# A change to a kernel

A Trainium2 kernel in raw Bass. Each change is traced through the code before it is run; then its result is given, and at the end why.

## The inputs

From the reference program:

~~~python
D_MODEL = 1024
BATCH = 1
SEQ = 1024
DEPTH = 1
DEC_BATCH = 1
DEC_SEQ = 32
PAST_LEN = 1024
CHUNK = 64
SSM_WIDTH = D_MODEL // 2
SSM_GROUP_CH = 16
SSM_GROUPS = SSM_WIDTH // SSM_GROUP_CH
SSM_STATE = 64
POOL_WIDTH = D_MODEL // 2
POOL_WINDOWS = (2, 4, 8, 16)
POOL_GROUPS = len(POOL_WINDOWS)
POOL_GROUP_CH = POOL_WIDTH // POOL_GROUPS
POOL_OUT_CH = D_MODEL // POOL_GROUPS
POOL_HIST = max(POOL_WINDOWS) - 1
IN_WIDTH = SSM_WIDTH + POOL_WIDTH + 2 * D_MODEL
D_FF = -(-8 * D_MODEL // (3 * 256)) * 256
RMS_EPS = 1e-6
A_RE_MAX = -1e-4
kernel_name = "s5_pool_gated_hybrid_stream_step"
~~~

The reference program's inputs, by name, type and shape:

~~~text
x_prompt: float32 [1, 1024, 1024]
x_sample: float32 [1, 32, 1024]
state_ssm_re: float32 [1, 1, 32, 64]
state_ssm_im: float32 [1, 1, 32, 64]
state_pool: float32 [1, 1, 15, 512]
g_mix: float32 [1, 1024]
w_in: float32 [1, 1024, 3072]
ssm_a_re: float32 [1, 32, 64]
ssm_a_im: float32 [1, 32, 64]
ssm_log_dt: float32 [1, 32]
ssm_b_re: float32 [1, 32, 64, 16]
ssm_b_im: float32 [1, 32, 64, 16]
ssm_c_re: float32 [1, 32, 16, 64]
ssm_c_im: float32 [1, 32, 16, 64]
ssm_d: float32 [1, 32, 16]
w_glu_a: float32 [1, 512, 1024]
w_glu_b: float32 [1, 512, 1024]
pool_w: float32 [1, 4, 128, 256]
pool_scale: float32 [1, 1024]
w_out: float32 [1, 1024, 1024]
g_ffn: float32 [1, 1024]
w_ffn_gate: float32 [1, 1024, 2816]
w_ffn_up: float32 [1, 1024, 2816]
w_ffn_down: float32 [1, 2816, 1024]
g_final: float32 [1024]
~~~

## The kernel

This version passes the check below. Parts that the changes do not touch are left out, as marked.

~~~python
from contextlib import ExitStack
import numpy as np
import concourse.bass as bass
from concourse import mybir
from concourse.alu_op_type import AluOpType as ALU
F32 = mybir.dt.float32
F32R = mybir.dt.float32r
I32 = mybir.dt.int32
ACT = mybir.ActivationFunctionType
ds = bass.ds
P = 128
D = 1024
SEQ, DEC = 1024, 32
T = SEQ + DEC
KD = D // P
BLK = T // 3
TT = -(-T // P)
W_SSM = W_POOL = D // 2
KS = W_SSM // P
G, H, NS = 32, 16, 64
PAIRS = G // 2
L = 8
NC = T // L
NCP = SEQ // L
NCG = NC + 1
SLOTS = NCG + 1
SEG, STEPS = 8, NCP // 8
WINDOWS = (2, 4, 8, 16)
HIST = 15
FF = 2816
FCH = FF // P // 2
EPS = 1e-6
XT_SLOTS = 4
SLAB = 8 * P
GELU_C = 2.0 * 0.7978845608028654
GELU_S = 0.044715 ** 0.5
TWO_PI = (6.28125, 0.0019350051879882812, 3.019916050561733e-07)
LN2 = (0.693359375, -2.12194440e-4)
EXP_POLY = [1.0 / 5040, 1.0 / 720, 1.0 / 120, 1.0 / 24, 1.0 / 6, 0.5, 1.0]
MAGIC = 12582912.0
S_GATE, T_GATE = 4, 4
S_POOL, T_POOL = 12, 12
S_GLU, T_GLU = 28, 32
S_OUT, T_OUT = 36, 48
S_FFN, T_FFN = 44, 56
S_DOWN, T_DOWN = 48, 60
T_LAST = T_DOWN + 8
HALF = T // 2
HB = HALF // 2
KH = KD // 2
PIECE = KH * P
N_LOOP = (FCH - 3) // 2
B11, T1, T2, B21, T3, B22, T4 = range(7)
S_COPY, P5_COPY, U2_COPY, U3_COPY = 1, 2, 3, 4
C11, C22, C12, C21 = 1, 2, 3, 4
CHUNKS = ((0, 384), (384, 384), (768, 288))
def hybrid_layer(nc, t_in, t_out):
    ctx = ExitStack()
    with ctx:
        def sb(name, shape, dt=F32, stack=ctx):
            return stack.enter_context(nc.sbuf_tensor(name, shape, dt))
        def overlay(*tensors):
            with ExitStack() as stack:
                return [sb(n, s, d, stack) for n, s, d in tensors]
        def sem(name):
            return ctx.enter_context(nc.semaphore(name))
        ident = sb("ident", [P, P])
        ones = sb("ones", [P, P])
        inv_count = sb("inv_count", [P, 4, 16])
        gains = sb("gains", [P, 4, KD])
        stage = sb("stage", [P, 2, SLAB])
        w_hi = sb("w_hi", [P, 2, SLAB], F32R)
        w_lo = sb("w_lo", [P, 2, SLAB], F32R)
        rstd_row = sb("rstd_row", [P, T])
        ss = sb("ss", [P, 4, TT])
        a8pow = sb("a8pow", [P, 2, STEPS, PAIRS])
        neg_a = sb("neg_a", [P, 2, PAIRS])
        pool_hist = sb("pool_hist", [P, 4, HIST])
        d_skip = sb("d_skip", [2 * H, PAIRS])
        eye2 = sb("eye2", [2 * H, H])
        out_state = sb("out_state", [P, 2, 2, PAIRS])
        zeros = sb("zeros", [P, 16])
        state0 = sb("state0", [P, 2, PAIRS])
        head = sb("head", [P, 16])
        base = ExitStack()
        x_hi = sb("x_hi", [P, KD, T], F32R, base)
        x_lo = sb("x_lo", [P, KD, T], F32R, base)
        U, S, TO, CA, W, UT, pl_hi, pl_lo, gate_t = overlay(
            ("U", [P, G, NCG], F32),
            ("S", [P, 2, PAIRS, SLOTS], F32),
            ("TO", [P, G, P], F32),
            ("CA", [P, 2, PAIRS, (L + 1) * H], F32),
            ("W", [P, 2, PAIRS, P], F32),
# ... lines 94 to 97 left out
        _, WT = overlay(("pad1", [P, G * NCG], F32), ("WT", [P, 2, PAIRS, P], F32))
# ... lines 99 to 123 left out
        _, YT = overlay(("pad9", [P, q_space], F32), ("YT", [P, KS, L, NCG], F32))
# ... lines 125 to 143 left out
        _, raw_a = overlay(("pad22", [P, lo_at], F32), ("raw_a", [P, 18, HALF], F32))
        _, low_a = overlay(("pad27", [P, lo_at], F32), ("low_a", [P, 18, HALF], F32R))
# ... lines 146 to 154 left out
        psum = ctx.enter_context(nc.psum_tensor("psum", [P, 8, 512], F32))
        bank_a, bank_b, aux = psum[:, 0:3, :], psum[:, 3:6, :], psum[:, 6:8, :]
        A3, B3 = bank_a[:, :, 0:BLK], bank_b[:, :, 0:BLK]
        def gate_at(n):
            return (gate0, gate1)[n][:, :] if n < 2 else gate_s[:, n % 2, :]
        def at_tile(buf, n):
            return buf[:, n, :] if isinstance(n, int) else buf[:, ds(n, 1), :].rearrange("p a t -> p (a t)")
        def last_bank(i):
            c = CHUNKS[i // KD][1]
            return (bank_a if i % 6 < 3 else bank_b)[:, i % 3, 0:c]
        def chunk(buf, i):
            c0, c = CHUNKS[i // KD]
            return buf[:, i % KD, c0:c0 + c]
        def sq_slot(i):
            b, n = i // KD, i % KD
            j = n - 3 if n > 5 else (5 * b + n - 1) % 3
            return sq_five[:, j, 0:CHUNKS[b][1]]
        def sq_adds(b):
            return KD - 1 + 5 * b
        def halves(buf_a, buf_b, j):
            if j == T4:
                return [(buf_a[:, 16:18, :], 0), (buf_b[:, 8:10, :], 2)]
            if j in (T3, B22):
                return [(buf_b[:, 4 * (j - T3):4 * (j - T3) + 4, :], 0)]
            return [(buf_a[:, 4 * j:4 * j + 4, :], 0)]
        def op_tile(j, k):
            ap, k0 = [h for h in halves(low_a, low_b, j) if h[1] <= k][-1]
            return op_hi[:, 4 * j + k, :], ap[:, k - k0, :]
        def raw_tile(j, k):
            ap, k0 = [h for h in halves(raw_a, raw_b, j) if h[1] <= k][-1]
            return ap[:, k - k0, :]
        def couple(q):
            return psum[:, 2 * q:2 * q + 2, 0:HB]
        def b2(ap):
            return ap.rearrange("p (b t) -> p b t", b=2)
# ... lines 190 to 196 left out
        def raw_piece(st, m, h):
            return pairs_at[st][:, m, h * PIECE:(h + 1) * PIECE]
        def product_raw(st, i):
            return (raw_piece(st, 0, 0), sum1[:, :], sum2, raw_piece(st, 0, 1), raw_piece(st, 0, 0), raw_piece(st, 0, 1),
                    raw_piece(st, 1, 1))[i]
        def quarter(q):
            return {C11: (0, 0), C12: (0, 1), C21: (1, 0), C22: (1, 1)}[q]
        def at_quarter(buf, q):
            m, h = quarter(q)
            return buf[:, m, h * HALF:(h + 1) * HALF]
        def fb(i, par):
            return 36 * i + (14 + 18 * par)
        def pb(i, par):
            return 44 * i + (14 + 22 * par)
        def gate_pair(i, par):
            return 4 * i + (2 + 2 * par)
        FB_END, PB_END = fb(N_LOOP, 0), pb(N_LOOP, 0)
        UP_END = 2 * FCH - 3
        def b3(ap):
            return ap.rearrange("p (b t) -> p b t", b=3)
# ... lines 217 to 246 left out
        ss_turned, hg_hi_ready, hg_lo_ready, sq_ready, sq_used = (
            sem("ss_turned"), sem("hg_hi_ready"), sem("hg_lo_ready"), sem("sq_ready"), sem("sq_used"))
        fs_ready, fh_ready, f_hi_ready, f_lo_ready = (
            sem("fs_ready"), sem("fh_ready"), sem("f_hi_ready"), sem("f_lo_ready"))
        norm_ready, t1_ready, t2_ready, t3_ready, t4_ready = (
            sem("norm_ready"), sem("t1_ready"), sem("t2_ready"), sem("t3_ready"), sem("t4_ready"))
        op_hi_ready, op_lo_ready = sem("op_hi_ready"), sem("op_lo_ready")
        pair_in, sums_ready = [sem("pair_in0"), sem("pair_in1")], sem("sums_ready")
        piece_hi, piece_lo = sem("piece_hi"), sem("piece_lo")
# ... lines 256 to 270 left out
        u_dram = nc.dram_tensor("u_scratch", [W_SSM, L, NCG], F32).ap()
        y_dram = nc.dram_tensor("y_scratch", [W_SSM, L, NCG], F32).ap()
        gate_dram = nc.dram_tensor("gate_scratch", [D, T], F32).ap()
        mp_dram = nc.dram_tensor("mp_scratch", [D, T], F32).ap()
        x_p, x_s = t_in["x_prompt"][0], t_in["x_sample"][0]
        def tok(tt):
            return min(P, T - tt * P)
        def slab3(slot):
            return stage[:, slot, :].rearrange("p (k n) -> p k n", n=P)
        def spill_mp(sp, g):
            for r in range(2):
                n = 2 * g + r
                sp.wait_ge(evac_done, T_POOL + 5 * g + 4 + r)
                sp.dma_start(mp_dram[n * P:(n + 1) * P, :], gate_t[:, r, :]).then_inc(mp_out[r], 16)
        block = ctx.enter_context(nc.Block())
        @block.sync
        def _(sp):
            def slab(s, slot, pieces):
                if not (isinstance(s, int) and s < 2):
                    sp.wait_ge(lo_ready, s - 1)
                for i, (dst, src) in enumerate(pieces):
                    sp.dma_start(dst, src).then_inc(stage_in[slot], 16)
            def load_xs(k):
                sp.dma_start(xs[:, k, :], xT[k * P:(k + 1) * P, :]).then_inc(xs_in[k], 16)
# ... lines 295 to 323 left out
            def gate_slab(n):
                c0 = 2 * W_SSM + n * P
                slab(S_GATE + n, n % 2, [(slab3(n % 2), w_in[:, :, c0:c0 + P])])
            def spill_gate(n):
                sp.wait_ge(gs_sig, n + 1)
                sp.dma_start(gate_dram[n * P:(n + 1) * P, :], gate_at(n)).then_inc(gate_out[n % 2], 16)
# ... lines 330 to 358 left out
            def pool_slab(g, i):
                c0 = W_SSM + g * P if i == 0 else 2 * W_SSM + D + (2 * g + i - 1) * P
                slab(S_POOL + 4 * g + i, i % 2, [(slab3(i % 2), w_in[:, :, c0:c0 + P])])
            def pool_w_slab(g):
                slab(S_POOL + 4 * g + 3, 1, [(stage[:, 1, 0:2 * P], pool_w[g])])
            def glu_slab(n):
                half = slab3(n % 2)
                slab(S_GLU + n, n % 2, [(half[:, 0:4], w_a[:, :, n * P:(n + 1) * P]),
                                        (half[:, 4:8], w_b[:, :, n * P:(n + 1) * P])])
# ... lines 368 to 414 left out
            def load_pair(st, w, f):
                for m in range(2):
                    sp.dma_start(pairs_at[st][:, m, :].rearrange("p (k n) -> p k n", n=P),
                                 w[:, :, ds(f * P + m * P, P)]).then_inc(pair_in[st], 16)
            def load_down(st, f):
                for r in range(2):
                    sp.dma_start(pairs_at[st][:, r, :].rearrange("p (k n) -> p k n", n=4 * P),
                                 w_d[:, ds(f, 2), r * 4 * P:(r + 1) * 4 * P]).then_inc(pair_in[st], 16)
# ... lines 423 to 457 left out
        def _(pe):
# ... lines 459 to 472 left out
            ALL = [(k * P, k) for k in range(KD)]
# ... lines 474 to 526 left out
            def pool_group(g):
                s0, t0 = 4 * g + S_POOL, 5 * g + T_POOL
                odd, even = (bank_b, bank_a) if g % 2 else (bank_a, bank_b)
                pe.wait_ge(lo_ready, s0 + 1)
                tile(t0, odd, 0, ALL, x_hi, x_lo)
                pe.wait_ge(lo_ready, s0 + 2)
                tile(t0 + 1, even, 1, ALL, x_hi, x_lo)
                pe.wait_ge(lo_ready, s0 + 3)
                tile(t0 + 2, odd, 0, ALL, x_hi, x_lo)
                pe.wait_ge(lo_ready, s0 + 4)
                pe.wait_ge(pooled_lo, g + 1)
                hi, lo = pl_hi[:, :].unsqueeze(1), pl_lo[:, :].unsqueeze(1)
                tile(t0 + 3, even, 1, [(0, 0)], hi, lo)
                tile(t0 + 4, odd, 1, [(P, 0)], hi, lo)
            def turn_v():
                pe.wait_ge(u_in, 16 * L)
# ... lines 543 to 607 left out
            for r, banks in enumerate((bank_a, bank_b)):
                pe.wait_ge(lo_ready, S_FFN + 3 + r)
                tile(T_FFN + 2 + r, banks, r, ALL, hg_hi, hg_lo)
            def down_first(n, r):
                if n % 4 == 0 and r == 0:
                    pe.wait_ge(lo_ready, S_DOWN + 1 + n // 4)
                if r == 0:
                    pe.wait_ge(evac_done, T_DOWN + n - 1)
                col = (4 * r + n % 4) * P
                for step, (w, x) in enumerate(((w_hi, f_hi), (w_hi, f_lo), (w_lo, f_hi))):
                    for b in range(3):
                        mm = pe.matmul((bank_b if n % 2 else bank_a)[:, b, 0:BLK], w[:, n // 4, col:col + P],
                                       x[:, r, b * BLK:(b + 1) * BLK], start=(r == 0 and step == 0),
                                       stop=(r == 1 and step == 2))
                if r:
                    mm.then_inc(tile_done, 1)
            def product(j, slot, q, first):
                out = couple(q)
                for k in range(KH):
                    hi, lo = op_tile(j, k)
                    for step, (w, x) in enumerate(((w_hi4, hi), (w_hi4, lo), (w_lo4, hi))):
                        for b in range(2):
                            mm = pe.matmul(out[:, b, :], w[:, slot, k * P:(k + 1) * P], x[:, b * HB:(b + 1) * HB],
                                           start=(first and k == 0 and step == 0), stop=(k == KH - 1 and step == 2),
                                           skip_group_check=True)
                mm.then_inc(prod_done, 1)
            def pair(p, f, s0, banks, free, fresh=False):
                qa, qb, qc = banks
                for i, j in enumerate((B11, T1, T2, B21, T3, B22, T4)):
                    if i in free:
                        pe.wait_ge(*free[i])
                    pe.wait_ge(piece_lo, f + i + 1)
                    if fresh:
                        pe.wait_ge(op_lo_ready, i + 1)
                    if i == 2:
                        pe.wait_ge(copied, 4 * p + S_COPY)
                    if i == 4:
                        pe.wait_ge(copied, 4 * p + U2_COPY)
                    if i == 6:
                        pe.wait_ge(copied, 4 * p + U3_COPY)
                    product(j, (s0 + i) % 4, (qb, qc, qb, qa, qb, qc, qb)[i], i in (0, 1, 3))
            def down(p, f, s0, d, n):
                if n == 0:
                    pe.wait_ge(c_taken, 4 * p + C11)
                elif n == 1:
                    pe.wait_ge(c_taken, 4 * p + C21)
                else:
                    pe.wait_ge(down_added, 8 * d + (n - 1))
                if n % 4 == 0:
                    pe.wait_ge(piece_lo, f + n // 2 + 2)
                for r in range(2):
                    slot = (s0 + 2 * (n // 4) + r) % 4
                    for step, (w, x) in enumerate(((w_hi4, f_hi), (w_hi4, f_lo), (w_lo4, f_hi))):
                        for b in range(3):
                            mm = pe.matmul((bank_b if n % 2 else bank_a)[:, b, 0:BLK], w[:, slot, (n % 4) * P:(n % 4 + 1) * P],
                                           x[:, r, b * BLK:(b + 1) * BLK], start=(r == 0 and step == 0),
                                           stop=(r == 1 and step == 2))
                mm.then_inc(prod_done, 1)
            pe.wait_ge(f_lo_ready, 1)
            for n in range(2):
                down_first(n, 0)
            pe.wait_ge(f_lo_ready, 2)
            for n in range(2):
                down_first(n, 1)
            for n in range(2, KD):
                for r in range(2):
                    down_first(n, r)
# ... lines 675 to 743 left out
        def _(act):
# ... lines 745 to 749 left out
            def landed(s):
                return 16 * (s // 2 + 1) + (64 if s >= S_OUT else 16 * ((s - S_GLU) // 2 + 1) if s >= S_GLU else 0)
            def half(s, h):
                act.wait_ge((second_in if h else stage_in)[s], 16)
                cols = slice(h * SLAB // 2, (h + 1) * SLAB // 2)
                act.activation(w_hi[:, s, cols], stage[:, s, cols], ACT.Copy).then_inc(hi_ready if h else first_half, 1)
            def take_hi(k):
                act.wait_ge(xs_in[k], 16)
                act.activation(x_hi[:, k, :], xs[:, k, :], ACT.Copy, scale=gains[:, 0, k:k + 1]).then_inc(x_hi_ready, 1)
            def square(tt):
                act.wait_ge(x_in[tt], 16)
                row = x_t[0:tok(tt), tt % XT_SLOTS, :]
                act.activation(row, row, ACT.Square, accum_out=ss[0:tok(tt), 0, tt:tt + 1]).then_inc(x_squared, 1)
# ... lines 763 to 795 left out
            def root(n):
                act.wait_ge(ms_ready, n)
                act.activation(ss[:, 1, :], ss[:, 0, :], ACT.Sqrt).then_inc(root_ready, 1)
# ... lines 799 to 804 left out
            def gate(n):
                act.wait_ge(evac_done, T_GATE + n + 1)
                act.activation(gate_at(n), gate_at(n), ACT.Sigmoid).then_inc(gs_sig, 1)
            def split_gate(n):
                split(S_GATE + n, n % 2, landed(S_GATE + n), T_GATE + n - 1)
# ... lines 810 to 825 left out
            def sigmoid_p(g, r):
                act.wait_ge(evac_done, 5 * g + T_POOL + 2 + r)
                act.activation(gate_t[:, r, :], gate_t[:, r, :], ACT.Sigmoid).then_inc(gp_sig, 1)
            act.wait_ge(gate_out[1], 16)
# ... lines 830 to 839 left out
            for n in (6, 7):
                split(S_POOL + n - (KD - 2), n % 2, landed(S_POOL + n - (KD - 2)), T_POOL + n - (KD - 1))
                gate(n)
            def stack_states():
# ... lines 844 to 856 left out
            def gelu(pair):
                for n in pair:
                    act.wait_ge(yt_in[n], 16)
                    if n >= 2:
                        act.wait_ge(y_val, n - 1)
                    act.activation(ge_a[:, n % 2, :], YT[:, n].rearrange("p j c -> p (j c)"), ACT.Square,
                                   scale=GELU_S).then_inc(y_sq, 1)
                for n in pair:
                    act.wait_ge(y_arg, n + 1)
                    act.activation(ge_b[:, n % 2, :], ge_a[:, n % 2, :], ACT.Sigmoid, scale=GELU_C).then_inc(y_sig, 1)
                for n in pair:
                    act.wait_ge(y_val, n + 1)
                    act.activation(y_hi[:, n, :], ge_c[:, n % 2, :], ACT.Copy).then_inc(y_hi_ready, 1)
# ... lines 870 to 875 left out
            for g in range(4):
                s0, t0 = 4 * g + S_POOL, 5 * g + T_POOL
                split(s0 + 2, 0, landed(s0 + 2), t0 + 1)
                if g == 1:
                    stack_states()
# ... lines 881 to 883 left out
                act.dma_start(t_out["pool"][:, 1, g, :], UP[:, T + HIST:T + 2 * HIST]).then_inc(pool_out, 16)
                split(s0 + 3, 1, landed(s0 + 3), t0 + 2, cols=2 * P)
                sigmoid_p(g, 0)
                if g == 2:
                    gelu((0, 1))
                split(s0 + 4, 0, landed(s0 + 4), t0 + 3)
                sigmoid_p(g, 1)
                split(s0 + 5, 1, landed(s0 + 5), t0 + 5)
                if g == 1:
                    take_y()
# ... lines 894 to 900 left out
            def squares(n, i0, src):
                if n >= 3:
                    act.wait_ge(sq_used, i0 + n - 2)
                act.activation(sq[:, n % 2, :] if n else sq_sum[:, :], src, ACT.Square).then_inc(sq_ready, 1)
# ... lines 905 to 909 left out
            def sig_f(t_gate):
                act.wait_ge(evac_done, t_gate + 1)
                act.activation(f_s[:, :], f_g[:, :], ACT.Sigmoid).then_inc(fs_ready, 1)
            def hi_f(r, count, to=f_hi):
                act.wait_ge(fh_ready, count)
                act.activation(to[:, r, :], f_h[:, :], ACT.Copy).then_inc(f_hi_ready, 1)
# ... lines 916 to 923 left out
            hi_f(1, 2)
            def op_high(j):
                if j in (B11, B21, B22):
                    act.wait_ge(norm_ready, {B11: KD // 2, B21: KD, B22: KD}[j])
                else:
                    act.wait_ge(*{T1: (t1_ready, 1), T2: (t2_ready, 1), T3: (t3_ready, 1), T4: (t4_ready, 2)}[j])
                for raw, k in halves(raw_a, raw_b, j):
                    ins = act.activation(op_hi[:, 4 * j + k:4 * j + k + raw.shape[1], :], raw, ACT.Copy)
                ins.then_inc(op_hi_ready, 1)
            def high(st, i, slot, done, sums=None, arrived=None):
                if arrived is not None:
# ... lines 935 to 939 left out
            SUMS = {1: 1, 2: 2, 4: 3, 5: 4}
            def pair_high(st, i, slot, done, p, arrived=None):
                high(st, i, slot, done, 4 * p + SUMS[i] if i in SUMS else None, arrived)
            def down_high(st, j, slot, done, arrived=None):
                if arrived is not None:
                    act.wait_ge(pair_in[st], arrived)
                act.wait_ge(prod_done, done)
                act.activation(w_hi4[:, slot % 4, :], raw_piece(st, j // 2, j % 2), ACT.Copy).then_inc(piece_hi, 1)
            def keep(to, q, done):
                act.wait_ge(prod_done, done)
                act.activation(b2(to), couple(q), ACT.Copy).then_inc(copied, 1)
            def sig_q(q, c, p):
                act.wait_ge(c_taken, 4 * p + q)
                act.wait_ge(sig_used, 4 * c + (q - 1))
                act.activation(part_g, at_quarter(gs, q), ACT.Sigmoid).then_inc(sig_ready, 1)
            def hi_q(q, c, p, to=f_hi):
                if q == C21:
                    act.wait_ge(c_taken, 4 * p + C21)
                else:
                    act.wait_ge(q_ready, 3 * c + q)
                act.activation(at_quarter(to, q), at_quarter(gs, q), ACT.Copy).then_inc(q_hi, 1)
            def gate_first(p, f0, st, s0, b, banks):
                qa, qb, qc = banks
                keep(part_s, qb, b + 1)
                pair_high(st, 4, s0 + 4, (prod_done, b + 1), p)
                keep(part_5, qc, b + 2)
                pair_high(st, 5, s0 + 5, (prod_done, b + 2), p)
                keep(part_u, qb, b + 3)
                pair_high(st, 6, s0 + 6, (prod_done, b + 3), p)
            def keep_gate_u3(p, qb, b):
                act.wait_ge(c_taken, 4 * p + C11)
                keep(part_s, qb, b + 5)
            def up_first(p, st, s0, b, banks, c):
                gate_first(p, None, st, s0, b, banks)
            act.wait_ge(tile_done, T_FFN + 4)
            op_high(B11)
            op_high(T1)
            pair_high(1, 0, 0, (tile_done, T_DOWN + 4), 0, 32)
            pair_high(1, 1, 1, (tile_done, T_DOWN + 4), 0)
            for j in (T2, B21, T3, B22):
                op_high(j)
            pair_high(1, 2, 2, (tile_done, T_DOWN + 8), 0)
            pair_high(1, 3, 3, (tile_done, T_DOWN + 8), 0)
            op_high(T4)
            gate_first(0, 0, 1, 0, 0, (1, 3, 0))
            pair_high(0, 0, 3, (prod_done, 4), 1, 32)
            keep_gate_u3(0, 3, 0)
            sig_q(C11, 0, 0)
            pair_high(0, 1, 4, (prod_done, 5), 1)
            sig_q(C22, 0, 0)
            pair_high(0, 2, 5, (prod_done, 6), 1)
            pair_high(0, 3, 6, (prod_done, 7), 1)
            sig_q(C12, 0, 0)
            sig_q(C21, 0, 0)
            def up_phase(p, st, s0, b, banks, c, coming, to=f_hi):
                qa, qb, qc = banks
                gate_first(p, None, st, s0, b, banks)
                coming(0)
                hi_q(C11, c, p, to)
                act.wait_ge(sig_used, 4 * c + 4)
                keep(part_g, qb, b + 5)
                coming(1)
                hi_q(C22, c, p, to)
                coming(2)
                hi_q(C12, c, p, to)
                coming(3)
                hi_q(C21, c, p, to)
            up_phase(1, 0, 3, 7, (0, 1, 3), 0,
                     lambda j: pair_high(1, j, 14 + j, (prod_done, 11 + j), 2, None if j else 64))
            with act.Fori(0, N_LOOP) as i:
                for par in range(2):
                    p, s0, b = gate_pair(i, par), (14 + 18 * par) % 4, pb(i, par)
                    c = 2 * i + (1 + par)
                    st = 1 - par
# ... lines 1014 to 1049 left out
            def chunk_root(b):
                act.wait_ge(ms_ready, 3 + b)
                cols = slice(3 * b, 3 * b + 3)
                act.activation(ss[:, 1, cols], ss[:, 0, cols], ACT.Sqrt).then_inc(root_ready, 1)
# ... lines 1054 to 1064 left out
                    chunk_root(b - 1)
            chunk_root(2)
        @block.gpsimd
        def _(pool):
            def lo(s, slot, cols=SLAB, hi=w_hi, to=w_lo):
                pool.wait_ge(hi_ready, s + 1)
                pool.tensor_tensor(to[:, slot, 0:cols], stage[:, slot, 0:cols], hi[:, slot, 0:cols],
                                   ALU.subtract).then_inc(lo_ready, 1)
            for s in range(8):
                lo(s, s % 2)
            pool.wait_ge(wt_ready, 1)
            pool.wait_ge(gate_out[0], 16)
            pool.memset(TO[:, :, :], 0.0).then_inc(to_zero, 1)
            for s in range(8, S_GLU):
                lo(s, s % 2, 2 * P if s >= S_POOL and s % 4 == 3 else SLAB)
            with pool.Fori(0, (S_OUT + 2 - S_GLU) // 2) as i:
                for r in range(2):
                    lo(2 * i + (S_GLU + r), r)
            for n in range(KD):
                lo(S_OUT + n + 2, n % 2)
                if n:
                    pool.wait_ge(sq_ready, n + 1)
                    if n >= 2:
                        pool.wait_ge(sq_used, n - 1)
                    pool.tensor_tensor(sq_sum[:, :], sq_sum[:, :], sq[:, n % 2, :], ALU.add).then_inc(sq_used, 1)
            for s in range(S_FFN + 2, S_DOWN + 2):
                lo(s, s % 2)
            def t_sum(j, a, b, ready):
                for (out, k), in zip(halves(raw_a, raw_b, j)):
                    n = out.shape[1]
                    ins = pool.tensor_tensor(out, halves(raw_a, raw_b, a)[0][0][:, k:k + n, :],
                                             halves(raw_a, raw_b, b)[0][0][:, k:k + n, :], ALU.subtract)
                    ins.then_inc(ready, 1)
            pool.wait_ge(t1_ready, 1)
            pool.wait_ge(norm_ready, KD)
            t_sum(T3, B22, T3, t3_ready)
            pool.wait_ge(t2_ready, 1)
            t_sum(T4, B21, T2, t4_ready)
            def low(st, i, slot, count):
                pool.wait_ge(piece_hi, count)
                pool.tensor_tensor(w_lo4[:, slot % 4, :], product_raw(st, i), w_hi4[:, slot % 4, :],
                                   ALU.subtract).then_inc(piece_lo, 1)
            def pair_low(st, s0, f, p, arrived):
                a11, a12, a21, a22 = [raw_piece(st, m, h) for m in range(2) for h in range(2)]
                pool.wait_ge(pair_in[st], arrived)
                pool.tensor_tensor(sum1[:, :], a21, a22, ALU.add).then_inc(sums_ready, 1)
                pool.wait_ge(sums_ready, 4 * p + 1)
                pool.tensor_tensor(sum2, sum1[:, :], a11, ALU.subtract).then_inc(sums_ready, 1)
                low(st, 0, s0, f + 1)
                pool.wait_ge(sums_ready, 4 * p + 2)
                pool.wait_ge(piece_lo, f + 1)
                pool.tensor_tensor(a11, a11, a21, ALU.subtract).then_inc(sums_ready, 1)
                for i in (1, 2, 3):
                    low(st, i, s0 + i, f + i + 1)
                pool.wait_ge(piece_lo, f + 4)
                pool.tensor_tensor(a12, a12, sum2, ALU.subtract).then_inc(sums_ready, 1)
                pool.wait_ge(sums_ready, 4 * p + 4)
                for i in (4, 5, 6):
                    low(st, i, s0 + i, f + i + 1)
                pool.wait_ge(piece_lo, f + 7)
            def down_low(st, s0, f):
                for j in range(4):
                    pool.wait_ge(piece_hi, f + j + 1)
                    pool.tensor_tensor(w_lo4[:, (s0 + j) % 4, :], raw_piece(st, j // 2, j % 2), w_hi4[:, (s0 + j) % 4, :],
                                       ALU.subtract).then_inc(piece_lo, 1)
            pair_low(1, 0, 0, 0, 32)
            pair_low(0, 3, 7, 1, 32)
# ... lines 1132 to 1151 left out
        def _(dve):
            steps = [0]
            def then(ins):
                steps[0] += 1
                ins.then_inc(dve_step, 1)
                dve.wait_ge(dve_step, steps[0])
            def tt_(out, a, b, op):
                return dve.tensor_tensor(out, a, b, op)
            MUL, ADD, SUB = ALU.mult, ALU.add, ALU.subtract
# ... lines 1161 to 1208 left out
            def scale_u(n):
                dve.wait_ge(evac_done, n + 1)
                tt_(UT[:, n, :, :], UT[:, n, :, :], rstd_u[:, :, :], MUL).then_inc(u_scaled, 1)
# ... lines 1212 to 1249 left out
            def bc_h(ap):
                return ap.unsqueeze(2).to_broadcast([P, PAIRS, H])
            dve.wait_ge(bc_in, 32)
            t1, t2 = [tmp_a[:, i * PAIRS * H:(i + 1) * PAIRS * H].rearrange("p (q h) -> p q h", h=H) for i in range(2)]
            cmul(BB[:, 0], BB[:, 1], bc_h(q[13]), bc_h(q[14]), b_raw[:, 0], b_raw[:, 1], t1, t2)
            for comp in range(2):
                for g2 in range(2):
                    half = slice(64 * g2, 64 * g2 + 64)
                    dve.tensor_copy(BD[half, comp, :, 16 * g2:16 * g2 + 16], BB[half, comp])
            def powers(tab, n, t1, t2):
                k = 1
                while k < n:
                    last = [tab[:, c, k - 1, :].unsqueeze(1).to_broadcast([P, k, PAIRS]) for c in range(2)]
                    cmul(tab[:, 0, k:2 * k, :], tab[:, 1, k:2 * k, :], tab[:, 0, 0:k, :], tab[:, 1, 0:k, :],
                         last[0], last[1], t1[:, 0:k, :], t2[:, 0:k, :])
                    k *= 2
            tp1, tp2 = pt[:, 14:22, :], pt[:, 22:30, :]
            powers(PW[:, :, 1:L + 1, :], L, tp1, tp2)
            dve.wait_ge(x_squared, TT)
            inverse_root(1, ss[:, 0, :], diag)
            def scale_all_u():
                take_rows(1, bank_b)
                dve.tensor_copy(rstd_u[:, :, 0:NCP], rstd_row[:, 0:SEQ].rearrange("p (c j) -> p j c", j=L))
                dve.memset(rstd_u[:, :, NCP:NCP + 1], 0.0)
                dve.memset(UT[:, :, :, NCP:NCP + 1], 0.0)
                then(dve.tensor_copy(rstd_u[:, :, NCP + 1:NCG], rstd_row[:, SEQ:T].rearrange("p (c j) -> p j c", j=L)))
                for n in range(KS):
                    scale_u(n)
                dve.wait_ge(u_scaled, KS)
            def gate(n):
                dve.wait_ge(tile_done, T_GATE + n + 1)
                if n >= 2:
                    dve.wait_ge(gate_out[n % 2], 16 * (n // 2))
                tt_(b3(gate_at(n)), bank3(T_GATE + n), b3(rstd_row[:, :]), MUL).then_inc(evac_done, 1)
            def bank3(t):
                return B3 if t % 2 else A3
            def take_pool(g):
                t0 = 5 * g + T_POOL
                banks = bank_b if t0 % 2 else bank_a
                if g == 0:
                    for q in gate_out:
                        dve.wait_ge(q, 16 * 4)
                    dve.wait_ge(inv_in, 64)
                    then(dve.memset(UP[:, 0:HIST], 0.0))
                else:
                    dve.wait_ge(pool_out, 32 * g)
                then(dve.tensor_copy(UP[:, HIST + SEQ:2 * HIST + SEQ], pool_hist[:, g, :]))
                dve.wait_ge(tile_done, t0 + 1)
                tt_(UP[:, HIST:HIST + 2 * BLK].rearrange("p (b t) -> p b t", b=2), banks[:, 0:2, 0:BLK],
                    rstd_row[:, 0:2 * BLK].rearrange("p (b t) -> p b t", b=2), MUL)
                tt_(UP[:, HIST + 2 * BLK:HIST + SEQ], banks[:, 2, 0:BLK - DEC], rstd_row[:, 2 * BLK:SEQ], MUL)
                tt_(UP[:, 2 * HIST + SEQ:], banks[:, 2, BLK - DEC:BLK], rstd_row[:, SEQ:], MUL).then_inc(evac_done, 1)
                dve.wait_ge(evac_done, t0 + 1)
                src, dst = UP, sum_a
                for k in range(g + 1):
                    sh = 1 << k
                    lo_i = 2 * sh - 1
                    then(tt_(dst[:, lo_i:], src[:, lo_i:], src[:, lo_i - sh:T + 2 * HIST - sh], ADD))
                    src, dst = dst, (sum_b if dst is sum_a else sum_a)
                w = WINDOWS[g]
                dve.scalar_tensor_tensor(dst[:, 0:SEQ], src[:, HIST:HIST + SEQ], 1.0 / w, UP[:, HIST:HIST + SEQ], MUL, SUB)
                dve.scalar_tensor_tensor(dst[:, SEQ:T], src[:, 2 * HIST + SEQ:], 1.0 / w, UP[:, 2 * HIST + SEQ:], MUL, SUB)
                then(tt_(head[:, :], src[:, HIST:HIST + 16], inv_count[:, g, :], MUL))
                tt_(dst[:, 0:16], head[:, :], UP[:, HIST:HIST + 16], SUB).then_inc(pooled_ready, 1)
                dve.wait_ge(pooled_hi, g + 1)
                tt_(pl_lo[:, :], dst[:, 0:T], pl_hi[:, :], SUB).then_inc(pooled_lo, 1)
            big = [P, PAIRS, L + 1, H]
            def big_of(t):
                return t[:, 0:PAIRS * 9 * H].rearrange("p (q k h) -> p q k h", q=PAIRS, h=H)
            pw = [PW[:, c].rearrange("p k q -> p q k").unsqueeze(3).to_broadcast(big) for c in range(2)]
            ct = [CT[:, c].unsqueeze(2).to_broadcast(big) for c in range(2)]
            ca = [CA[:, c].rearrange("p q (k h) -> p q k h", h=H) for c in range(2)]
            tt_(big_of(tmp_a), ct[0], pw[0], MUL)
            then(tt_(big_of(tmp_b), ct[1], pw[1], MUL))
            then(tt_(ca[0], big_of(tmp_a), big_of(tmp_b), SUB))
            scale_all_u()
            gate(0)
            tt_(big_of(tmp_a), ct[0], pw[1], MUL)
            then(tt_(big_of(tmp_b), ct[1], pw[0], MUL))
            dve.scalar_tensor_tensor(CA[:, 1].rearrange("p q c -> p (q c)"), tmp_a[:, :], -1.0, tmp_b[:, :], MUL,
                                     SUB).then_inc(ca_ready, 1)
            mid = [P, PAIRS, L, H]
            def mid_of(t):
                return t[:, 0:PAIRS * L * H].rearrange("p (q k h) -> p q k h", q=PAIRS, h=H)
            pw = [PW[:, c, 0:L, :].rearrange("p k q -> p q k").unsqueeze(3).to_broadcast(mid) for c in range(2)]
            bb = [BB[:, c].unsqueeze(2).to_broadcast(mid) for c in range(2)]
# ... lines 1336 to 1358 left out
            def mark(ins):
                steps[0] += 1
                ins.then_inc(dve_step, 1)
                return steps[0]
# ... lines 1363 to 1365 left out
                def f(ap):
                    return ap.rearrange("p (c q s) -> p c q s", c=2, q=PAIRS) if len(shape) == 4 else \
                        ap.rearrange("p (c q) -> p c q", c=2)
                def bc(ap, like):
                    return ap.unsqueeze(2).to_broadcast(like) if len(shape) == 4 else ap
# ... lines 1371 to 1382 left out
            def scan_steps(i0, i1, scratch=(sc_a, sc_b)):
                for i in range(i0, i1):
                    advance(both[:, :, :, :, i], both[:, :, :, :, i - 1], 0, scratch)
            def scan_ends(s0, s1):
                for s in range(s0, s1):
                    advance(both[:, :, :, s, STEPS - 1], both[:, :, :, s - 1, STEPS - 1], STEPS - 1)
            def scan_sample():
                for k in range(NCP + 2, SLOTS):
                    advance(S[:, :, :, k], S[:, :, :, k - 1], 0)
            FILLS = ((0, 6), (6, 5), (11, 5))
            def scan_fill(c, parts):
                for q0, w in parts:
                    shape = [P, w, SEG - 1, STEPS - 1]
                    n = w * (SEG - 1) * (STEPS - 1)
                    end = [x[:, q0:q0 + w, 0:SEG - 1, STEPS - 1].unsqueeze(3).to_broadcast(shape) for x in seg]
                    apw = [a8pow[:, k, 0:STEPS - 1, q0:q0 + w].rearrange("p i q -> p q i").unsqueeze(2).to_broadcast(shape)
                           for k in range(2)]
                    u1 = sc_a[:, 0:n].rearrange("p (q s i) -> p q s i", q=w, s=SEG - 1)
                    u2 = sc_b[:, 0:n].rearrange("p (q s i) -> p q s i", q=w, s=SEG - 1)
                    dst = seg[c][:, q0:q0 + w, 1:SEG, 0:STEPS - 1]
                    tt_(u1, end[0], apw[c], MUL)
                    then(tt_(u2, end[1], apw[1 - c], MUL))
                    then(tt_(sc_a[:, 0:n], sc_a[:, 0:n], sc_b[:, 0:n], SUB if c == 0 else ADD))
                    if q0 == 11:
                        tt_(dst, dst, u1, ADD).then_inc(s_ready, 1)
                        dve.wait_ge(s_ready, c + 1)
                    else:
                        then(tt_(dst, dst, u1, ADD))
# ... lines 1411 to 1423 left out
            scan_steps(13, STEPS)
            scan_ends(1, SEG)
            scan_sample()
            def gelu(pair):
                for n in pair:
                    y = YT[:, n].rearrange("p j c -> p (j c)")
                    dve.wait_ge(y_sq, n + 1)
                    dve.scalar_tensor_tensor(ge_a[:, n % 2, :], ge_a[:, n % 2, :], 1.0, y, ADD, MUL).then_inc(y_arg, 1)
                for n in pair:
                    dve.wait_ge(y_sig, n + 1)
                    if n >= 2:
                        dve.wait_ge(y_hi_ready, n - 1)
                    s = ge_b[:, n % 2, :].rearrange("p (j c) -> p j c", c=NCG)
                    c = ge_c[:, n % 2, :]
                    tt_(c[:, 0:SEQ].rearrange("p (c j) -> p j c", j=L), YT[:, n, :, 0:NCP], s[:, :, 0:NCP], MUL)
                    tt_(c[:, SEQ:T].rearrange("p (c j) -> p j c", j=L), YT[:, n, :, NCP + 1:], s[:, :, NCP + 1:],
                        MUL).then_inc(y_val, 1)
                for n in pair:
                    dve.wait_ge(y_hi_ready, n + 1)
                    tt_(y_lo[:, n, :], ge_c[:, n % 2, :], y_hi[:, n, :], SUB).then_inc(y_lo_ready, 1)
            def pool_gate(g, r):
                t = 5 * g + T_POOL + 1 + r
                dve.wait_ge(tile_done, t + 1)
                if g:
                    dve.wait_ge(mp_out[r], 16 * g)
                tt_(b3(gate_t[:, r, :]), bank3(t), b3(rstd_row[:, :]), MUL).then_inc(evac_done, 1)
            def pool_last(g, r):
                t = 5 * g + T_POOL + 3 + r
                dve.wait_ge(gp_sig, 2 * g + r + 1)
                dve.wait_ge(tile_done, t + 1)
                dve.scalar_tensor_tensor(b3(gate_t[:, r, :]), bank3(t), gains[:, 3, 2 * g + r:2 * g + r + 1],
                                         b3(gate_t[:, r, :]), MUL, MUL).then_inc(evac_done, 1)
            for g in range(4):
                take_pool(g)
                pool_gate(g, 0)
                if g == 0:
                    scan_fill(0, FILLS[:1])
                if g == 2:
                    gelu((0, 1))
                pool_gate(g, 1)
                for r in range(2):
                    pool_last(g, r)
                if g == 0:
                    scan_fill(0, FILLS[1:])
                    scan_fill(1, FILLS)
                if g == 2:
                    gelu((2, 3))
            def merge(n, m, r):
                dve.wait_ge(tile_done, n * 2 + (T_GLU + 1))
                if not (isinstance(n, int) and n == 0):
                    dve.wait_ge(merged_ready, n)
                dve.wait_ge(gate_in[r], m * 16 + 16)
                tt_(b3(glu_a[:, :]), A3, b3(sig_s[:, r, :]), MUL).then_inc(evac_done, 1)
                dve.wait_ge(evac_done, n * 2 + (T_GLU + 1))
                dve.wait_ge(b_sig, n + 1)
                tt_(glu_a[:, :], glu_a[:, :], glu_b[:, :], MUL).then_inc(evac_done, 1)
                dve.wait_ge(evac_done, n * 2 + (T_GLU + 2))
                dve.wait_ge(mp_in[r], m * 16 + 16)
                tt_(at_tile(merged, n), glu_a[:, :], pool_t[:, r, :], ADD).then_inc(merged_ready, 1)
                dve.wait_ge(m_hi_ready, n + 1)
                tt_(at_tile(x_lo, n), at_tile(merged, n), at_tile(x_hi, n), SUB).then_inc(m_lo_ready, 1)
            for r in range(2):
                merge(r, 0, r)
            with dve.Fori(1, 4) as m:
                for r in range(2):
                    merge(2 * m + r, m, r)
            for n in range(KD):
                dve.wait_ge(tile_done, T_OUT + n + 1)
                dve.wait_ge(xt_in[n], 16)
                tt_(b3(hT[:, n, :]), B3 if n % 2 else A3, b3(hT[:, n, :]), ADD).then_inc(evac_done, 1)
                dve.wait_ge(hg_hi_ready, n + 1)
                dve.scalar_tensor_tensor(hg_lo[:, n, :], hT[:, n, :], gains[:, 1, n:n + 1], hg_hi[:, n, :], MUL,
                                         SUB).then_inc(hg_lo_ready, 1)
            dve.wait_ge(ss_turned, 1)
            inverse_root(2, aux[:, 0, 0:TT], diag2)
            take_rows(2, bank_a)
            def hidden_gate(r):
                dve.wait_ge(tile_done, T_FFN + 2 * r + 1)
                tt_(b3(f_g[:, :]), A3, b3(rstd_row[:, :]), MUL).then_inc(evac_done, 1)
            def hidden_silu(r):
                dve.wait_ge(evac_done, T_FFN + 2 * r + 1)
                dve.wait_ge(fs_ready, r + 1)
                then(tt_(f_g[:, :], f_g[:, :], f_s[:, :], MUL))
            def hidden_up(r):
                dve.wait_ge(tile_done, T_FFN + 2 * r + 2)
                tt_(b3(f_u[:, :]), B3, b3(rstd_row[:, :]), MUL).then_inc(evac_done, 1)
                dve.wait_ge(evac_done, T_FFN + 2 * r + 2)
                tt_(f_h[:, :], f_g[:, :], f_u[:, :], MUL).then_inc(fh_ready, 1)
            def hidden_lo(r):
                dve.wait_ge(f_hi_ready, r + 1)
                tt_(f_lo[:, r, :], f_h[:, :], f_hi[:, r, :], SUB).then_inc(f_lo_ready, 1)
            def norm(k):
                for h in range(2):
                    j = ((B11, T3), (B21, B22))[k // KH][h]
                    cols = slice(h * HALF, (h + 1) * HALF)
                    ins = dve.scalar_tensor_tensor(raw_tile(j, k % KH), hT[:, k, cols], gains[:, 1, k:k + 1], rstd_row[:, cols],
                                                   MUL, MUL)
                ins.then_inc(norm_ready, 1)
            def op_low(j):
                dve.wait_ge(op_hi_ready, j + 1)
                for (raw, k), (low, _) in zip(halves(raw_a, raw_b, j), halves(low_a, low_b, j)):
                    ins = tt_(low, raw, op_hi[:, 4 * j + k:4 * j + k + raw.shape[1], :], SUB)
                ins.then_inc(op_lo_ready, 1)
            def whole(j):
                return halves(raw_a, raw_b, j)[0][0]
            def add_first(n):
                dve.wait_ge(tile_done, T_DOWN + n + 1)
                tt_(b3(hT[:, n, :]), B3 if n % 2 else A3, b3(hT[:, n, :]), ADD).then_inc(evac_done, 1)
            def add_down(b, n):
                dve.wait_ge(prod_done, b + 8 + n)
                tt_(b3(hT[:, n, :]), B3 if n % 2 else A3, b3(hT[:, n, :]), ADD).then_inc(down_added, 1)
            def mul_q(q, c):
                dve.wait_ge(sig_ready, 4 * c + q)
                tt_(at_quarter(gs, q), at_quarter(gs, q), part_g, MUL).then_inc(sig_used, 1)
            def gate_take(p, b, banks, c):
                qa, qb, qc = banks
                dve.wait_ge(prod_done, b + 4)
                dve.wait_ge(copied, 4 * p + S_COPY)
                tt_(b2(at_quarter(gs, C11)), couple(qa), b2(part_s), ADD).then_inc(c_taken, 1)
                dve.wait_ge(copied, 4 * p + U3_COPY)
                tt_(at_quarter(gs, C22), part_s, part_5, ADD).then_inc(c_taken, 1)
                mul_q(C11, c)
                dve.wait_ge(prod_done, b + 6)
                tt_(b2(at_quarter(gs, C12)), couple(qc), b2(part_u), ADD).then_inc(c_taken, 1)
                mul_q(C22, c)
                dve.wait_ge(prod_done, b + 7)
                dve.tensor_copy(b2(at_quarter(gs, C21)), couple(qb)).then_inc(c_taken, 1)
                mul_q(C12, c)
                mul_q(C21, c)
            def times(q, c, x, p):
                dve.wait_ge(c_taken, 4 * p + q)
                tt_(at_quarter(gs, q), at_quarter(gs, q), x, MUL).then_inc(q_ready, 1)
            def low_q(q, c, to):
                dve.wait_ge(q_hi, 4 * c + q)
                tt_(at_quarter(to, q), at_quarter(gs, q), at_quarter(f_hi if to is f_lo else f2_hi, q), SUB).then_inc(q_lo, 1)
# ... lines 1559 to 1574 left out
                tt_(b2(at_quarter(gs, C21)), couple(qb), b2(at_quarter(gs, C21)), MUL).then_inc(c_taken, 1)
                dve.wait_ge(c_taken, 4 * p + C21)
                low_q(C12, c, to)
                low_q(C21, c, to)
            def add_last(i):
                dve.wait_ge(tile_done, T_LAST + i + 1)
                tt_(chunk(hT, i), last_bank(i), chunk(hT, i), ADD).then_inc(evac_done, 1)
            def chunk_rstd(b):
                dve.wait_ge(ss_turned, 2 + b)
                inverse_root(3 + b, aux[:, 0, 3 * b:3 * b + 3], diag3, slice(3 * b, 3 * b + 3))
            def scale_last(i):
                c = CHUNKS[i // KD][1]
                dve.wait_ge(row_ready, 3 + i // KD)
                dve.wait_ge(evac_done, T_LAST + i + 1)
                dve.wait_ge(sq_ready, KD + i + 1)
                dve.scalar_tensor_tensor(chunk(hT, i), chunk(hT, i), gains[:, 2, i % KD:i % KD + 1], aux[:, 1, 0:c], MUL,
                                         MUL).then_inc(y_scaled, 1)
            hidden_gate(0)
            for k in (0, 1):
                norm(k)
            hidden_silu(0)
            for k in (2, 3):
                norm(k)
            hidden_up(0)
            dve.wait_ge(norm_ready, 4)
            tt_(whole(T1), whole(T3), whole(B11), SUB).then_inc(t1_ready, 1)
            hidden_lo(0)
            norm(4)
            norm(5)
            hidden_gate(1)
            norm(6)
            norm(7)
            hidden_silu(1)
            dve.wait_ge(norm_ready, KD)
            dve.wait_ge(t1_ready, 1)
            tt_(whole(T2), whole(B22), whole(T1), SUB).then_inc(t2_ready, 1)
            hidden_up(1)
            hidden_lo(1)
            for n in range(3):
                add_first(n)
            op_low(B11)
            add_first(3)
            op_low(T1)
            add_first(4)
            op_low(T2)
            add_first(5)
            op_low(B21)
            add_first(6)
            add_first(7)
            op_low(T3)
            op_low(B22)
            op_low(T4)
            gate_take(0, 0, (1, 3, 0), 0)
            up_take(1, 7, (0, 1, 3), 0)
            with dve.Fori(0, N_LOOP) as i:
                for par in range(2):
                    p, b, c = gate_pair(i, par), pb(i, par), 2 * i + (1 + par)
                    gate_take(p, b, (0, 2, 3), c)
                    for n in range(KD):
                        add_down(b, n)
                    up_take(p + 1, b + 15, (2, 3, 0), c)
            gate_take(UP_END - 1, PB_END, (0, 2, 3), FCH - 2)
            up_take(UP_END, PB_END + 7, (2, 1, 0), FCH - 2, f2_lo)
            for i in range(3 * KD):
                n, b = i % KD, i // KD
                add_last(i)
                if b and n == 0:
                    chunk_rstd(b - 1)
                if b and n >= 3:
                    for m in ((0, 1), (2, 3), (4, 5), (6, 7), ())[n - 3]:
                        scale_last(KD * (b - 1) + m)
            chunk_rstd(2)
            for n in range(KD):
                scale_last(2 * KD + n)
INPUTS = ["x_prompt", "x_sample", "state_ssm_re", "state_ssm_im", "state_pool", "g_mix", "w_in", "ssm_a_re", "ssm_a_im",
          "ssm_log_dt", "ssm_b_re", "ssm_b_im", "ssm_c_re", "ssm_c_im", "ssm_d", "w_glu_a", "w_glu_b", "pool_w",
          "pool_scale", "w_out", "g_ffn", "w_ffn_gate", "w_ffn_up", "w_ffn_down", "g_final"]
OUTPUTS = {"y": (D, T), "states": (P, 2, 2, PAIRS), "pool": (P, 2, 4, HIST)}
def kernel(**inputs):
    import concourse.bacc as bacc
    from concourse.bass_utils import run_bass_kernel_spmd
    arrays = {name: np.ascontiguousarray(inputs[name]) for name in INPUTS}
    arrays["c_ident"] = np.eye(P, dtype=np.float32)
# ... lines 1658 to 1663 left out
    def by_state(a):
        return a.reshape(PAIRS, 2, NS, -1).transpose(1, 2, 0, 3).reshape(P, PAIRS, -1)
# ... lines 1666 to 1676 left out
    t_in = {n: nc.dram_tensor(f"in_{n}", a.shape, F32, kind="ExternalInput").ap() for n, a in arrays.items()}
    t_out = {n: nc.dram_tensor(f"out_{n}", s, F32, kind="ExternalOutput").ap() for n, s in OUTPUTS.items()}
# ... lines 1679 to 1685 left out
~~~

## The check

Each version is built for the chip and then run in the instruction-level simulator with its race detector on. The run must end, and the outputs must be finite and agree with the reference within bounds. A version can fail by a data race, a semaphore race, a deadlock, NaN or inf, wrong values, a read of memory that it has not written, or a refusal by the build. The simulator fills memory that was never written with NaN and refuses most reads of bytes that still belong to an earlier tile.

## Change 1, to the kernel above

~~~diff
--- before.py
+++ after.py
@@ -51,6 +51,7 @@
 PIECE = KH * P
 N_LOOP = (FCH - 3) // 2
 B11, T1, T2, B21, T3, B22, T4 = range(7)
+MADE = (B11, T1, B21, T2, T3, B22, T4)
 S_COPY, P5_COPY, U2_COPY, U3_COPY = 1, 2, 3, 4
 C11, C22, C12, C21 = 1, 2, 3, 4
 CHUNKS = ((0, 384), (384, 384), (768, 288))
@@ -638,7 +639,7 @@
                         pe.wait_ge(*free[i])
                     pe.wait_ge(piece_lo, f + i + 1)
                     if fresh:
-                        pe.wait_ge(op_lo_ready, i + 1)
+                        pe.wait_ge(op_lo_ready, MADE.index(j) + 1)
                     if i == 2:
                         pe.wait_ge(copied, 4 * p + S_COPY)
                     if i == 4:
@@ -972,12 +973,12 @@
             def up_first(p, st, s0, b, banks, c):
                 gate_first(p, None, st, s0, b, banks)
             act.wait_ge(tile_done, T_FFN + 4)
-            op_high(B11)
-            op_high(T1)
+            for j in (B11, T1, B21, T2):
+                op_high(j)
             pair_high(1, 0, 0, (tile_done, T_DOWN + 4), 0, 32)
             pair_high(1, 1, 1, (tile_done, T_DOWN + 4), 0)
-            for j in (T2, B21, T3, B22):
-                op_high(j)
+            op_high(T3)
+            op_high(B22)
             pair_high(1, 2, 2, (tile_done, T_DOWN + 8), 0)
             pair_high(1, 3, 3, (tile_done, T_DOWN + 8), 0)
             op_high(T4)
@@ -1095,6 +1096,7 @@
                     ins = pool.tensor_tensor(out, halves(raw_a, raw_b, a)[0][0][:, k:k + n, :],
                                              halves(raw_a, raw_b, b)[0][0][:, k:k + n, :], ALU.subtract)
                     ins.then_inc(ready, 1)
+            pool.wait_ge(f_lo_ready, 2)
             pool.wait_ge(t1_ready, 1)
             pool.wait_ge(norm_ready, KD)
             t_sum(T3, B22, T3, t3_ready)
@@ -1283,7 +1285,7 @@
                 tt_(b3(gate_at(n)), bank3(T_GATE + n), b3(rstd_row[:, :]), MUL).then_inc(evac_done, 1)
             def bank3(t):
                 return B3 if t % 2 else A3
-            def take_pool(g):
+            def take_up(g):
                 t0 = 5 * g + T_POOL
                 banks = bank_b if t0 % 2 else bank_a
                 if g == 0:
@@ -1299,6 +1301,8 @@
                     rstd_row[:, 0:2 * BLK].rearrange("p (b t) -> p b t", b=2), MUL)
                 tt_(UP[:, HIST + 2 * BLK:HIST + SEQ], banks[:, 2, 0:BLK - DEC], rstd_row[:, 2 * BLK:SEQ], MUL)
                 tt_(UP[:, 2 * HIST + SEQ:], banks[:, 2, BLK - DEC:BLK], rstd_row[:, SEQ:], MUL).then_inc(evac_done, 1)
+            def pool_sums(g):
+                t0 = 5 * g + T_POOL
                 dve.wait_ge(evac_done, t0 + 1)
                 src, dst = UP, sum_a
                 for k in range(g + 1):
@@ -1454,7 +1458,9 @@
                 dve.scalar_tensor_tensor(b3(gate_t[:, r, :]), bank3(t), gains[:, 3, 2 * g + r:2 * g + r + 1],
                                          b3(gate_t[:, r, :]), MUL, MUL).then_inc(evac_done, 1)
             for g in range(4):
-                take_pool(g)
+                if g != 1:
+                    take_up(g)
+                pool_sums(g)
                 pool_gate(g, 0)
                 if g == 0:
                     scan_fill(0, FILLS[:1])
@@ -1465,7 +1471,9 @@
                     pool_last(g, r)
                 if g == 0:
                     scan_fill(0, FILLS[1:])
-                    scan_fill(1, FILLS)
+                    scan_fill(1, FILLS[:1])
+                    take_up(1)
+                    scan_fill(1, FILLS[1:])
                 if g == 2:
                     gelu((2, 3))
             def merge(n, m, r):
@@ -1520,7 +1528,7 @@
                                                    MUL, MUL)
                 ins.then_inc(norm_ready, 1)
             def op_low(j):
-                dve.wait_ge(op_hi_ready, j + 1)
+                dve.wait_ge(op_hi_ready, MADE.index(j) + 1)
                 for (raw, k), (low, _) in zip(halves(raw_a, raw_b, j), halves(low_a, low_b, j)):
                     ins = tt_(low, raw, op_hi[:, 4 * j + k:4 * j + k + raw.shape[1], :], SUB)
                 ins.then_inc(op_lo_ready, 1)
@@ -1605,23 +1613,24 @@
             norm(6)
             norm(7)
             hidden_silu(1)
+            hidden_up(1)
+            hidden_lo(1)
             dve.wait_ge(norm_ready, KD)
             dve.wait_ge(t1_ready, 1)
             tt_(whole(T2), whole(B22), whole(T1), SUB).then_inc(t2_ready, 1)
-            hidden_up(1)
-            hidden_lo(1)
-            for n in range(3):
-                add_first(n)
+            add_first(0)
             op_low(B11)
+            add_first(1)
+            add_first(2)
+            op_low(T1)
             add_first(3)
-            op_low(T1)
+            op_low(B21)
             add_first(4)
             op_low(T2)
             add_first(5)
-            op_low(B21)
             add_first(6)
+            op_low(T3)
             add_first(7)
-            op_low(T3)
             op_low(B22)
             op_low(T4)
             gate_take(0, 0, (1, 3, 0), 0)
~~~

### Trace

1. The hunks in order.
 - `MADE` is a new constant: B11, T1, B21, T2, T3, B22, T4, that is (0, 1, 3, 2, 4, 5, 6).
 - PE `pair`: the `op_lo_ready` threshold becomes `MADE.index(j) + 1`.
 - ACT: `op_high(B21)` and `op_high(T2)` move ahead of `pair_high(1, 0, ...)` and `pair_high(1, 1, ...)`; T3 and B22 stay after those two.
 - GpSimd: a new `pool.wait_ge(f_lo_ready, 2)` before the T3 and T4 sums.
 - DVE: `take_pool` becomes `take_up` plus `pool_sums`; `take_up(1)` moves into the scan fills of g = 0. It touches UP, a PSUM bank group and `evac_done`.
 - DVE `op_low`: the `op_hi_ready` threshold becomes `MADE.index(j) + 1`.
 - DVE tail: `hidden_up(1)` and `hidden_lo(1)` go before the T2 subtraction; the `add_first`/`op_low` interleaving changes and B21 precedes T2.

2. Do the counts agree? ACT now issues B11, T1, B21, T2, T3, B22, T4, so `op_hi_ready` is 1 to 7 in that order. DVE issues `op_low` in the same order and waits 1, 2, 3, 4, 5, 6, 7. On PE, i = 2 (T2) waits `op_lo_ready` 4, i = 3 (B21) waits 3, and the others wait i + 1. Each threshold names the right operand.

3. Does the new order deadlock? ACT's `op_high(T2)` needs `t2_ready`, which DVE raises after `hidden_lo(1)`. That needs `f_hi_ready` 2 from `hi_f(1, 2)`, which ACT issues before any `op_high`. `hi_f(1, 2)` needs `fh_ready` 2 from `hidden_up(1)`, now earlier on DVE than before. GpSimd's `f_lo_ready` 2 comes from the same `hidden_lo(1)`, and the `lo` calls for slabs up to 49 sit before that wait, so PE's `lo_ready` needs of 49 and 50 do not hang on it. PE's `down_first(n, 0)` for n = 2 needs `evac_done` 61, from `add_first(0)`, and n = 7 needs 66, from `add_first(5)`. DVE meets `add_first(5)` after `op_low(T2)`, which needs `op_hi_ready` 4, and ACT reaches that without waiting on tile_done T_DOWN + 4. No cycle appears.

4. `take_up(1)` early: is `evac_done` still in step? T_POOL is 12. `pool_last(0, 1)` brings it to 17, `take_up(1)` (t0 = 17) makes it 18, and `pool_sums(1)` waits 18. Its own wait is `tile_done` 18; PE's tile 17 needs `lo_ready` 17, slab 16, split by ACT inside g = 0. ACT's `stack_states` sits in g = 1, after that split, so the remaining `scan_fill(1, FILLS[1:])` is not needed for tile 17. UP's old reader outside DVE is the output DMA, covered by `dve.wait_ge(pool_out, 32 * g)` = 32. Whether UP could share bytes with `sc_a` is in left-out lines. This place shows no fault in print.

5. Where do the moved operands live? The overlay lines are `("pad22", [P, lo_at], F32), ("raw_a", [P, 18, HALF], F32)` followed directly by `("pad27", [P, lo_at], F32), ("low_a", [P, 18, HALF], F32R)`. `overlay` closes its stack on return, so both calls start at the same place, have the same pad, and give `raw_a` and `low_a` identical bytes. `op_low(j)` therefore writes `raw - op_hi` over the raw operand. After `op_low(B21)`, raw slots 12 to 15 hold only the low part; after `op_low(T2)`, slots 8 to 11 do.

6. Who still reads raw B21 and T2? GpSimd: `t_sum(T4, B21, T2, t4_ready)` reads `raw_a[:, 12:16]` and `raw_a[:, 8:12]` in two instructions, k 0:2 and 2:4. So `op_low(B21)` and `op_low(T2)` on DVE must follow both. What ordered that before? The old ACT code put `op_high(T2)` and `op_high(B21)` behind `pair_high(1, 1, ...)`, which passes `SUMS[1]` = 1 to `high`. Lines of `high` are left out, but the printed argument is the `sums_ready` count, and GpSimd raises `sums_ready` only in `pair_low`, after the T4 sum in its stream. The new order takes these two `op_high` calls off that path.

7. Does anything in the new code replace it? Before `op_low(B21)` DVE meets `op_hi_ready` 3 and the waits of `add_first(0)` to `add_first(3)`, tile_done up to T_DOWN + 4.
 - `op_hi_ready` 3 follows B11 (`norm_ready` 4), T1 (`t1_ready` 1) and B21 (`norm_ready` 8), all raised by DVE.
 - PE tiles 60 to 63 need `f_lo_ready`, `evac_done` and `lo_ready` 49; the last is raised by GpSimd's `lo` loop, which comes before `t_sum`.
 For `op_low(T2)`: `op_hi_ready` 4 adds only `t2_ready`, again DVE's own; `add_first(4)` adds `lo_ready` 50, still from that earlier loop. Neither path includes `t3_ready`, `t4_ready` or `sums_ready`.

8. Could the new `f_lo_ready` wait close it? It goes the other way: it holds GpSimd until `hidden_lo(1)`, which delays the T3 and T4 sums and gives DVE no signal of their end. The T4 sum then waits `t2_ready` 1, which DVE raises before `op_low`. So the T4 read follows the T2 write, but nothing puts the later overwrite behind the read. The Trainium skill's architecture overview says engines run their own streams and synchronise only through semaphores, so no implicit order exists.

9. The other in-place overwrites, for completeness: `op_low(B11)` is behind `dve.wait_ge(t1_ready, 1)`, raised by the T1 subtraction that read B11. T1's last raw reader is the T2 subtraction on DVE, which `t2_ready` marks; DVE does not wait for `t2_ready`, but `add_first(0)`, behind that subtraction, raises `evac_done` to 61, PE's `down_first(n, 0)` for n = 2 waits for it, and `add_first(2)` waits for that tile's `tile_done` before `op_low(T1)`. `op_low(T3)` and `op_low(B22)` need `op_hi_ready` 5 and 6; ACT's `op_high(T3)` waits `t3_ready` 1, after the GpSimd T3 sum that read B22 and T3. `op_low(T4)` is behind `t4_ready` 2. Only B21 and T2 are bare.

10. Weighing. The counts, the deadlock paths and the early `take_up(1)` hold in the printed lines. The unordered pair is the GpSimd read of raw B21 and T2 in the T4 sum against the DVE write of `low_a` over the same bytes. It is unordered on every schedule, whichever side happens to run first, so a race detector should report it; wrong values in T4 would be a later consequence on a bad schedule. The forecast is a data race in SBUF.

Verdict before the run: it fails with a data race (chance of passing: 6 in 100).

### Result

The version failed with a data race.

~~~text
RaceCondition: Single-core race (core 0)
WRITE(low_a) without proper synchronization with prior op READ(raw_a) which is Pool instruction #65, but this WRITE is only synchronized with Pool instructions through #62.
Prior Instruction I-7046 :  PL TensorTensor wait:S[t2_ready]>=1 out=[dt.float32@raw_a_set+8448:[[9504, 128], [1, 1056]]] in=[dt.float32@raw_a_set+6336:[[9504, 128], [1, 1056]], dt.float32@raw_a_set+4224:[[9504, 128], [1, 1056]]] op=AluOpType.subtract  update:S[t4_ready]++1
Current Instruction I-8403 : DVE TensorTensor wait:S[op_hi_ready]>=3 out=[dt.float32r@low_a_set+6336:[[9504, 128], [1, 2112]]] in=[dt.float32@raw_a_set+6336:[[9504, 128], [1, 2112]], dt.float32r@op_hi_set+6336:[[14784, 128], [1, 2112]]] op=AluOpType.subtract  update:S[op_lo_ready]++1
~~~

## Trying a fix

Steps 5 to 8 found this fault: I-7046 (Pool #65, the first T4 sum) against I-8403 (`op_low(B21)`), sharing bytes from +6336. Pool is covered only through #62. A DVE wait for both `t4_ready` increments before `op_low(B21)` also covers `op_low(T2)` and keeps the new order.

~~~diff
--- before.py
+++ after.py
@@ -1625,4 +1625,5 @@
             op_low(T1)
             add_first(3)
+            dve.wait_ge(t4_ready, 2)
             op_low(B21)
             add_first(4)
~~~

Both T4 instructions raise `t4_ready`, so the value 2 puts their reads of B21 and T2 before either overwrite. Their inputs `t1_ready`, `norm_ready`, `t2_ready` and `f_lo_ready` are raised by DVE earlier, so the wait should close no cycle. No count or allocation changes. The remaining risk is a later race over left-out overlays, through the earlier `op_high` calls or the shifted `op_low` calls, that this message hid; it weighs lightly. Chance of passing: 88 in 100.

The patched version passed the check.

The pass confirms that the reported race is gone and that the added wait closes no cycle; the patched version was not run on a chip. It cures the fault: both T4 reads now end before either overwrite. What it gives up is any overlap of `op_low(B21)`, and of the DVE work behind it, with the T4 sum. The wait could also stand inside `op_low` for B21 and T2.

## Why change 1 failed

The deciding rule is the architecture overview's in the Trainium skill: engines are ordered only by semaphores. In the older kernel ACT ran `op_high(T2)` and `op_high(B21)` after `pair_high(1, 1, ...)`, whose `sums_ready` count GpSimd raises after the T4 sum; `high` likely waits for it, in left-out lines. A chip could be harmed: T4 could be made from low parts (not run).

The trace in hindsight. Steps 5 to 8 decided it: the shared bytes, the GpSimd reader, the missing GpSimd signal before `op_low(B21)`, and a new wait that points the other way. Step 6 rested partly on `high`, whose wait is left out, and step 4 left open whether UP shares bytes with `sc_a`. The patched version keeps the early `take_up(1)`, the reordered counts and the `f_lo_ready` wait, so the simulator accepts those; it also agrees with step 9, since one new wait for B21 and T2 was enough.

To carry over. When producers are reordered and an operand is overwritten in place through an overlay, list every engine that still reads the old bytes, and check that each overwrite's waits cover that reader's completion, directly or through a chain of waits, and not only the producer's count.
